# A change to a kernel

A Trainium2 kernel in raw Bass for eight cores. Each change is traced through the code before it is run; then its result is given, and at the end why.

## The inputs

From the reference program:

~~~python
D_MODEL = 1024
BATCH = 8
SEQ = 2048
DEPTH = 1
CTX_LEN = 256
GRID_W = 64
CHUNK = 64
EPS = 1e-6
RET_HEADS = 4
RET_DK = 256
RET_DV = 512
RET_QK = RET_HEADS * RET_DK
RET_V = RET_HEADS * RET_DV
ROPE_THETA = 10000.0
ROPE_FREQS = RET_DK // 4
SSD_INNER = 2 * D_MODEL
SSD_HEADDIM = 64
SSD_HEADS = SSD_INNER // SSD_HEADDIM
SSD_GROUPS = 8
SSD_HPG = SSD_HEADS // SSD_GROUPS
SSD_STATE = 128
SSD_BC = SSD_GROUPS * SSD_STATE
SSD_CONV_W = 5
SSD_CONV_DIM = SSD_INNER + 2 * SSD_BC
SSD_NORM_GROUP = SSD_INNER // SSD_GROUPS
N_BRANCH = 2
IN_SIZES = (RET_QK, RET_QK, RET_V, RET_V, SSD_INNER, SSD_CONV_DIM, 2 * SSD_HEADS, N_BRANCH * D_MODEL)
IN_OFFSETS = tuple(int(o) for o in np.cumsum(IN_SIZES)[:-1])
IN_DIM = int(sum(IN_SIZES))
def setup_inputs(seed: int = 0) -> dict:
    key = jax.random.key(seed)
    ks = jax.random.split(key, 20)
    nrm = lambda k, shape, scale: jax.random.normal(k, shape, jnp.float32) * scale
    x = nrm(ks[0], (BATCH, SEQ, D_MODEL), 1.0)
    c = nrm(ks[1], (BATCH, D_MODEL), 1.0)
    ctx = nrm(ks[2], (BATCH, CTX_LEN, D_MODEL), 1.0)
    c_ctx = nrm(ks[3], (D_MODEL,), 1.0)
    w_mod = nrm(ks[4], (DEPTH, D_MODEL, 3 * D_MODEL), 0.5 * D_MODEL ** -0.5)
    b_mod = nrm(ks[5], (DEPTH, 3 * D_MODEL), 0.02)
    norm_pre_w = 1.0 + nrm(ks[6], (DEPTH, D_MODEL), 0.02)
    norm_post_w = 1.0 + nrm(ks[7], (DEPTH, D_MODEL), 0.02)
    w_in = nrm(ks[8], (DEPTH, D_MODEL, IN_DIM), D_MODEL ** -0.5)
    gamma0 = 1.0 - 2.0 ** (-5.0 - np.arange(RET_HEADS))
    ret_decay = (jnp.asarray(np.log(gamma0 / (1.0 - gamma0)), jnp.float32)[None, None, :]
                 + nrm(ks[9], (DEPTH, 2, RET_HEADS), 0.1))
    ret_gn_w = 1.0 + nrm(ks[10], (DEPTH, RET_V), 0.02)
    ssd_conv_w = nrm(ks[11], (DEPTH, SSD_CONV_W, SSD_CONV_DIM), SSD_CONV_W ** -0.5)
    ssd_conv_b = nrm(ks[12], (DEPTH, SSD_CONV_DIM), 0.02)
    dt0 = jnp.exp(jax.random.uniform(ks[13], (DEPTH, 2, SSD_HEADS), jnp.float32,
                                     float(np.log(1e-3)), float(np.log(1e-1))))
    ssd_dt_bias = dt0 + jnp.log(-jnp.expm1(-dt0))
    ssd_a_log = jnp.log(jax.random.uniform(ks[14], (DEPTH, 2, SSD_HEADS), jnp.float32, 1.0, 16.0))
    ssd_D = 1.0 + nrm(ks[15], (DEPTH, SSD_HEADS), 0.1)
    ssd_norm_w = 1.0 + nrm(ks[16], (DEPTH, SSD_INNER), 0.02)
    w_ret_o = nrm(ks[17], (DEPTH, RET_V, D_MODEL), RET_V ** -0.5)
    w_ssd_o = nrm(ks[18], (DEPTH, SSD_INNER, D_MODEL), SSD_INNER ** -0.5)
    w_out = nrm(ks[19], (DEPTH, D_MODEL, D_MODEL), D_MODEL ** -0.5)
    return {'x': x, 'c': c, 'ctx': ctx, 'c_ctx': c_ctx, 'w_mod': w_mod, 'b_mod': b_mod,
            'norm_pre_w': norm_pre_w, 'norm_post_w': norm_post_w, 'w_in': w_in,
            'ret_decay': ret_decay, 'ret_gn_w': ret_gn_w, 'ssd_conv_w': ssd_conv_w,
            'ssd_conv_b': ssd_conv_b, 'ssd_dt_bias': ssd_dt_bias, 'ssd_a_log': ssd_a_log,
            'ssd_D': ssd_D, 'ssd_norm_w': ssd_norm_w, 'w_ret_o': w_ret_o, 'w_ssd_o': w_ssd_o,
            'w_out': w_out}
~~~

## The kernel

This version passes the check below. Parts that the changes do not touch are left out, as marked.

~~~python
import numpy as np
import ml_dtypes
from contextlib import ExitStack
import concourse.bass as bass
import concourse.mybir as mybir
from concourse.bass_utils import run_bass_kernel_spmd
F32 = mybir.dt.float32
BF16 = mybir.dt.bfloat16
AF = mybir.ActivationFunctionType
ALU = mybir.AluOpType
EPS = 1e-6
NTOK = 2304
NCTX = 256
NLAT = 2048
V_NPW, V_BMOD, V_CONVW, V_CONVB, V_GNW, V_SNW, V_D, V_DTB, V_AL, NV = 0, 8, 32, 192, 224, 240, 256, 272, 273, 274
R_NPOST, R_BG, R_D, R_DTB, R_ALOG, R_RDEC, NR = 0, 1024, 2048, 2080, 2144, 2208, 2216
RS = 2048
def order(keys):
    return {k: i + 1 for i, k in enumerate(keys)}
def build_program():
    nc = bass.Bass("TRN2", target_bir_lowering=False)
    def din(name, shape, dt=F32):
        return nc.dram_tensor(name, list(shape), dt, kind="ExternalInput").ap()
    x_d = din("x", [NLAT, 1024])
# ... lines 25 to 43 left out
    yrT_d = nc.dram_tensor("yrT_scr", [2048, NLAT], BF16, kind="Internal").ap()
# ... lines 45 to 48 left out
    ysT_d = nc.dram_tensor("ysT_scr", [2048, NLAT], BF16, kind="Internal").ap()
    w_in_v = w_in_d.rearrange("(kc p) n -> p kc n", p=128)
    w_mod_v = w_mod_d.rearrange("(kc p) n -> p kc n", p=128)
    w_out_v = w_out_d.rearrange("(kc p) n -> p kc n", p=128)
    w_o_v = [w_ret_o_d.rearrange("(kc p) n -> p kc n", p=128), w_ssd_o_d.rearrange("(kc p) n -> p kc n", p=128)]
    with ExitStack() as st:
        def sb(name, shape, dt, stack=st):
            return stack.enter_context(nc.sbuf_tensor(name, list(shape), dt))
        def sem(name):
            return st.enter_context(nc.semaphore(name))
        ps_all = st.enter_context(nc.psum_tensor("ps_all", [128, 4096], F32))
        def bank(i, n=1):
            return ps_all[:, i * 512:(i + n) * 512]
        hT = sb("hT", [128, 8, NTOK], BF16)
        vecs = sb("vecs_s", [128, NV], F32)
# ... lines 64 to 74 left out
        with ExitStack() as ph:
# ... lines 76 to 107 left out
            def sync_0(e):
                for dst, src in ((vecs, vecs_d), (identb, identb_d), (swapb, swapb_d), (ropec, ropec_d)):
                    e.dma_start(out=dst[:], in_=src[:, :]).then_inc(s_const, 16)
# ... lines 111 to 117 left out
                for t in range(18):
                    if t >= 3:
                        e.wait_ge(s_xb, t - 2)
                    src = ctx_d[t * 128:(t + 1) * 128, :] if t < 2 else x_d[(t - 2) * 128:(t - 1) * 128, :]
                    e.dma_start(out=xt0[t % 3][:], in_=src).then_inc(s_xt[t % 3], 16)
# ... lines 123 to 138 left out
            def vector_0(e):
# ... lines 140 to 145 left out
                e.tensor_tensor(out=modv[:], in0=ps_mod.rearrange("p (a b) -> p a b", b=2),
                                in1=vecs[:, V_BMOD:V_BMOD + 24].unsqueeze(2).broadcast_to([128, 24, 2]), op=ALU.add).then_inc(s_modv, 1)
                e.wait_ge(s_modv, 1)
                e.scalar_tensor_tensor(out=sc1[:], in0=modv[:, 8:16, :], scalar=1.0,
                                       in1=vecs[:, V_NPW:V_NPW + 8].unsqueeze(2).broadcast_to([128, 8, 2]),
                                       op0=ALU.add, op1=ALU.mult).then_inc(s_modv, 1)
                e.tensor_copy(out=shf[:], in_=modv[:, 0:8, :]).then_inc(s_modv, 1)
                e.tensor_tensor(out=Gt0[:], in0=ps_gate, in1=rowsb[:, 1024:2048], op=ALU.add).then_inc(s_gt, 1)
                e.wait_ge(s_gt, 1)
                e.tensor_tensor(out=Gt0[:], in0=Gt0[:], in1=rowsb[:, 0:1024], op=ALU.mult).then_inc(s_gt, 1)
                e.wait_ge(s_modv, 3)
                for t in range(18):
# ... lines 158 to 163 left out
                    e.tensor_scalar(out=xb0[t % 2][:], in0=xt0[t % 3][:], scalar1=rs0[:, t:t + 1], scalar2=None, op0=ALU.mult).then_inc(s_xb, 1)
# ... lines 165 to 200 left out
        s_yst = [sem("s_yst%d" % i) for i in range(2)]
        with ExitStack() as ph:
            wst = [sb("wstR%d" % i, [128, 8, 256], F32, ph) for i in range(2)]
            wbf = [sb("wbfR%d" % i, [128, 8, 256], BF16, ph) for i in range(3)]
            KT = sb("KT", [128, 2, NTOK], BF16, ph)
            QT = sb("QT", [128, 2, NLAT], BF16, ph)
# ... lines 207 to 238 left out
            s_wst = [sem("s_wstR%d" % i) for i in range(2)]
# ... lines 240 to 303 left out
            def sync_R(e):
                def load(h, u):
                    n = N_UNIT[h, u] - 1
                    if n >= 2:
                        e.wait_ge(s_cast, n - 1)
                    c0 = unit_col(h, u)
                    e.dma_start(out=wst[n % 2][:], in_=w_in_v[:, :, c0:c0 + 256]).then_inc(s_wst[n % 2], 16)
# ... lines 311 to 313 left out
                for h in range(4):
# ... lines 315 to 319 left out
                    for c in range(8):
                        n = 8 * h + c
                        e.wait_ge(s_yc, n + 1)
                        dst = yrT_d[h * 512:(h + 1) * 512, 256 * c:256 * c + 256].rearrange("(fc p) t -> p fc t", p=128)
                        e.dma_start(out=dst, in_=yT[n % 2][:]).then_inc(s_yst[n % 2], 16)
                for i in range(2):
                    e.wait_ge(s_yst[i], 16 * 16)
                end_phase(e, 2)
            def scalar_R(e):
# ... lines 329 to 341 left out
                def cast(h, u):
                    n = N_UNIT[h, u] - 1
                    e.wait_ge(s_wst[n % 2], 16 * (n // 2 + 1))
                    if n >= 3:
                        e.wait_ge(s_psp, UNIT_END[n - 3])
                    e.activation(out=wbf[n % 3][:], in_=wst[n % 2][:], func=AF.Copy).then_inc(s_cast, 1)
                def state_copy(h, d, j):
                    n = 16 * h + 8 * d + j
                    e.wait_ge(s_up, n + 1)
                    if d == 0:
                        dst = Sb[:, 7 - j, :]
                    else:
                        dst = Sf[j % 2][:]
                        if 8 * h + j >= 2:
                            e.wait_ge(s_y, 2 * (8 * h + j - 1))
                    e.activation(out=dst, in_=S32[d][:], func=AF.Copy).then_inc(s_scp, 1)
                def key_evac(h, j):
# ... lines 359 to 361 left out
                    for p in range(2):
                        ins = e.activation(out=Ktm[0][:, t0 + p:t0 + n:2, :], in_=pst[:, 0:n * 256].rearrange("p (t i) -> p t i", i=256)[:, p:n:2, :],
                                           func=AF.Copy, scale=t_kd[0][p])
                    ins.then_inc(s_kf, 1)
                def evac(h, u, done):
                    if unit_of(u) not in done:
                        done.add(unit_of(u))
                        cast(h, unit_of(u))
                    bk = PSP[USES.index(u) % 5]
                    e.wait_ge(s_psp, N_PSP[(h,) + u])
                    if u[0] == "s1" and u[3] < 0:
                        e.activation(out=KT[:, u[2], 0:256], in_=bank(bk)[:, 0:256], func=AF.Copy).then_inc(s_pa, 1)
                    elif u[0] == "s1":
# ... lines 375 to 377 left out
                        e.activation(out=xsb[n % 3][:], in_=bank(bk), func=AF.Copy, scale=1.0 if u[1] == "k" else 1.0 / 16.0).then_inc(s_pa, 1)
                    elif u[0] == "v":
                        e.activation(out=Vt[:, u[2], u[1] * 256:(u[1] + 1) * 256], in_=bank(bk)[:, 0:256], func=AF.Copy).then_inc(s_pa, 1)
# ... lines 381 to 383 left out
                for h in range(4):
# ... lines 385 to 390 left out
                    for m in MIX:
                        if m == "g":
                            evac(h, next(gs), done)
                        elif m[0] == "t":
# ... lines 395 to 397 left out
                    for c in range(10):
# ... lines 399 to 413 left out
                        if c >= 2:
                            n = 8 * h + c - 2
                            e.wait_ge(s_trR, n + 1)
                            if n >= 2:
                                e.wait_ge(s_yst[n % 2], 16 * (n // 2))
                            e.activation(out=yT[n % 2][:].rearrange("p f (q i) -> p q f i", q=2),
                                         in_=pst[:, 0:1024].rearrange("p (q f i) -> p q f i", q=2, f=4), func=AF.Copy).then_inc(s_yc, 1)
                end_phase(e, 2)
            def vector_R(e):
                def update(h, d, j):
# ... lines 424 to 434 left out
                    else:
                        e.scalar_tensor_tensor(out=S32[d][:], in0=S32[d][:], scalar=t_g[d], in1=psd, op0=ALU.mult, op1=ALU.add).then_inc(s_up, 1)
                def key_evac(h, j):
                    e.wait_ge(s_kf, 5 * h + j + 1)
                    t0, n = KGRP[j]
                    for p in range(2):
                        ins = e.tensor_scalar(out=Ktm[1][:, t0 + p:t0 + n:2, :], in0=pst[:, 0:n * 256].rearrange("p (t i) -> p t i", i=256)[:, p:n:2, :],
                                              scalar1=t_kd[1][p], scalar2=None, op0=ALU.mult)
                    ins.then_inc(s_kb, 1)
                for h in range(4):
                    e.wait_ge(s_t1a, h + 1)
                    e.scalar_tensor_tensor(out=tab[:, 0:512], in0=rtab[:, 0:512], scalar=nlg[:, h:h + 1], in1=tab[:, 0:512],
                                           op0=ALU.mult, op1=ALU.max).then_inc(s_tmx, 1)
                    for i, u in enumerate(KQ):
                        if u[0] == "s1" and u[3] < 0:
                            continue
# ... lines 451 to 454 left out
                        if u[0] == "s1":
# ... lines 456 to 458 left out
                            e.scalar_tensor_tensor(out=v3(rt[2 * (n % 2)][:]), in0=v3(bank(bk)), scalar=1.0 if kind == "k" else 1.0 / 16.0,
                                                   in1=cosb[dc][:, crow, :], op0=ALU.mult, op1=ALU.mult).then_inc(s_pd, 1)
                        else:
                            e.wait_ge(s_psp, N_PSP[(h,) + u])
                            e.tensor_tensor(out=v3(rt[2 * (n % 2) + 1][:]), in0=v3(bank(bk)), in1=sinb[dc][:, crow, :], op=ALU.mult).then_inc(s_pd, 1)
                    e.wait_ge(s_tab, h + 1)
                    for m in MIX:
                        if m[0] == "t":
                            key_evac(h, int(m[1]))
                        elif m[0] == "s":
                            update(h, 0, int(m[1]))
                    e.wait_ge(s_rope, 16 * (h + 1))
                    for c in range(9):
                        if c < 8:
# ... lines 473 to 477 left out
                            e.tensor_tensor(out=M[n % 2][:], in0=bank(6).rearrange("p (k i) -> p k i", k=2), in1=t_mask, op=ALU.mult).then_inc(s_mask, 1)
                            e.tensor_tensor(out=Qf[n % 2][:], in0=QT[:, :, 256 * c:256 * c + 256], in1=t_row[0].unsqueeze(1).broadcast_to([128, 2, 256]),
                                            op=ALU.mult).then_inc(s_qf, 1)
                        if c >= 1:
# ... lines 482 to 494 left out
                            for qt in range(2):
                                sl = 2 * (n % 2) + qt
                                e.wait_ge(s_rc, 2 * n + qt + 1)
                                e.scalar_tensor_tensor(out=nmr[:, sl:sl + 1], in0=mv[:, sl, 0:1], scalar=-1.0, in1=rstd[:, sl:sl + 1],
                                                       op0=ALU.mult, op1=ALU.mult).then_inc(s_nm, 1)
                end_phase(e, 2)
            def tensor_R(e):
                def project(h, u, done):
# ... lines 503 to 510 left out
                    elif h >= 1:
# ... lines 512 to 520 left out
                    if unit_of(u) not in done:
                        done.add(unit_of(u))
                        e.wait_ge(s_cast, un + 1)
                    for kc in range(8):
                        if u[0] == "s1":
                            t0, n = (0, 256) if u[3] < 0 else (256 + u[3] * 512, 512)
                            ins = e.matmul(bank(bk)[:, 0:n], lhsT=wv[:, kc, u[2] * 128:(u[2] + 1) * 128], rhs=hT[:, kc, t0:t0 + n],
                                           start=(kc == 0), stop=(kc == 7))
                        else:
                            ins = e.matmul(bank(bk)[:, 0:256], lhsT=hT[:, kc, u[2] * 128:(u[2] + 1) * 128], rhs=wv[:, kc, :],
                                           start=(kc == 0), stop=(kc == 7))
# ... lines 532 to 566 left out
                for h in range(4):
# ... lines 568 to 571 left out
                    for m in MIX:
                        if m == "g":
                            project(h, next(gs), done)
                        elif m[0] == "t":
# ... lines 576 to 615 left out
            def gpsimd_R(e):
                for h in range(4):
                    for x in ROT:
# ... lines 619 to 621 left out
                        dst = KT[:, dc, 256 + qb * 512:256 + (qb + 1) * 512] if kind == "k" else QT[:, dc, qb * 512:(qb + 1) * 512]
                        e.tensor_tensor(out=dst, in0=rt[2 * (n % 2)][:], in1=rt[2 * (n % 2) + 1][:], op=ALU.add).then_inc(s_rope, 1)
                    e.wait_ge(s_rope, 16 * (h + 1))
                    e.wait_ge(s_tab, h + 1)
                    for c in range(9):
                        if c < 8:
# ... lines 628 to 630 left out
                            e.tensor_tensor(out=Qb[n % 2][:], in0=QT[:, :, 256 * c:256 * c + 256], in1=t_row[1].unsqueeze(1).broadcast_to([128, 2, 256]),
                                            op=ALU.mult).then_inc(s_qb, 1)
                        if c >= 1:
                            n = 8 * h + c - 1
                            for qt in range(2):
                                e.wait_ge(s_yn, 2 * n + qt + 1)
                                if n >= 2:
                                    e.wait_ge(s_trR, n - 1)
                                e.tensor_tensor(out=yg[2 * (n % 2) + qt][:], in0=yn[qt][:], in1=Gs[:, 2 * (c - 1) + qt, :], op=ALU.mult).then_inc(s_yg, 1)
                end_phase(e, 2)
            sync_R(nc.sync)
            scalar_R(nc.scalar)
# ... lines 643 to 650 stand in the diff
            identf = sb("identf_s", [64, 64], F32, ph)
            msk = sb("msk", [64, NTOK], F32, ph)
            dt = sb("dt", [64, NTOK], F32, ph)
            av = sb("av", [64, NTOK], F32, ph)
            cum = sb("cum", [64, NTOK], F32, ph)
            nl = sb("nl", [64, NTOK], F32, ph)
            wt = sb("wt", [64, NTOK], F32, ph)
            rest = [sb("rest%d" % i, [64, NTOK], F32, ph) for i in range(2)]
            hi = [[sb("hi%d_%d" % (i, k), [64, NTOK], BF16, ph) for k in range(3)] for i in range(2)]
            ec = sb("ec", [64, NLAT], BF16, ph)
            tot = sb("tot", [64, 17], F32, ph)
            ets = sb("ets", [64, 16], F32, ph)
# ... lines 663 to 692 left out
            def sync_D(e):
                e.dma_start(out=wdtf[:], in_=w_in_v[:, :, 12288:12352]).then_inc(s_wdt, 16)
# ... lines 695 to 699 left out
                e.dma_start(out=etp[:], in_=et_d.rearrange("a s -> (a s)").unsqueeze(0).partition_broadcast(128)).then_inc(s_etp, 16)
# ... lines 701 to 709 left out
            def scalar_D(e):
                e.activation(out=aexp[:], in_=vecs[0:64, V_AL:V_AL + 1], func=AF.Exp).then_inc(s_aexp, 1)
                e.wait_ge(s_wdt, 16)
                e.activation(out=wdt[:], in_=wdtf[:], func=AF.Copy).then_inc(s_wdtc, 1)
                for b in range(5):
                    t0, n = (0, 256) if b == 0 else (256 + (b - 1) * 512, 512)
                    e.wait_ge(s_dtp, b + 1)
                    e.activation(out=dt[:, t0:t0 + n], in_=bank(b)[0:64, 0:n], func=AF.Exp, bias=vecs[0:64, V_DTB:V_DTB + 1]).then_inc(s_dte, 1)
# ... lines 718 to 728 left out
                e.activation(out=hi[0][0][:], in_=cum[:], func=AF.Copy).then_inc(s_hi, 1)
# ... lines 730 to 732 left out
                e.activation(out=hi[1][0][:], in_=nl[:], func=AF.Copy).then_inc(s_hi, 1)
                for i in range(2):
                    e.wait_ge(s_r1, i + 1)
                    e.activation(out=hi[i][1][:], in_=rest[i][:], func=AF.Copy).then_inc(s_mid, 1)
                for j in range(3):
                    e.wait_ge(s_wtr, j + 1)
                    e.activation(out=wall[:, 6 * j:6 * j + 6, :], in_=bank(5 + j)[:, 0:384].rearrange("p (t q) -> p t q", q=64),
                                 func=AF.Copy).then_inc(s_wtc, 1)
                end_phase(e, 3)
            def vector_D(e):
# ... lines 743 to 746 left out
                e.tensor_scalar(out=av[:], in0=dt[:], scalar1=aexp[:, 0:1], scalar2=-1.0, op0=ALU.mult, op1=ALU.mult).then_inc(s_av, 1)
                e.wait_ge(s_av, 1)
                e.wait_ge(s_cD, 32)
                e.tensor_tensor_scan(out=cum[:], data0=msk[:], data1=av[:], initial=0.0, op0=ALU.mult, op1=ALU.add).then_inc(s_scan, 1)
# ... lines 751 to 758 left out
                e.tensor_tensor(out=cum[32:64, :], in0=cum[32:64, :], in1=av[32:64, :], op=ALU.add).then_inc(s_cum, 1)
# ... lines 760 to 763 left out
                e.tensor_tensor(out=wt[:, 0:NCTX], in0=tot[:, 0:1].broadcast_to([64, NCTX]), in1=nl[:, 0:NCTX], op=ALU.add).then_inc(s_wsum, 1)
                e.tensor_tensor(out=lat(wt), in0=tot[:, 1:17].unsqueeze(2).broadcast_to([64, 16, 128]), in1=lat(nl), op=ALU.add).then_inc(s_wsum, 1)
# ... lines 766 to 772 left out
            def tensor_D(e):
                e.wait_ge(s_wdtc, 1)
                for b in range(5):
                    t0, n = (0, 256) if b == 0 else (256 + (b - 1) * 512, 512)
                    for kc in range(8):
                        ins = e.matmul(bank(b)[0:64, 0:n], lhsT=wdt[:, kc, :], rhs=hT[:, kc, t0:t0 + n], start=(kc == 0), stop=(kc == 7))
# ... lines 779 to 794 left out
        s_yd = [sem("sS_yd%d" % k) for k in range(2)]
        with ExitStack() as ph:
            wst = sb("wstS", [128, 8, 128], F32, ph)
# ... lines 798 to 801 left out
            BT = sb("BT", [128, 2308], BF16, ph)
# ... lines 803 to 821 left out
            etv = etp[:].rearrange("p (d g h s) -> p d g h s", d=2, g=8, h=4)
            b5b = bank(5).bitcast(BF16)
            s_cS = sem("sS_cS")
            s_wst = sem("sS_wstS")
# ... lines 826 to 836 left out
            s_add = sem("sS_add")
            s_scp = sem("sS_scpS")
            s_sg = [sem("sS_sg%d" % i) for i in range(2)]
# ... lines 840 to 860 left out
            N_PP = order(PP)
# ... lines 862 to 864 left out
            N_U = order(UNITS)
# ... lines 866 to 878 left out
            N_B5 = order(B5)
# ... lines 880 to 894 left out
            def sync_S(e):
                def wload(u):
# ... lines 897 to 900 left out
                    e.dma_start(out=wst[:], in_=w_in_v[:, :, c0:c0 + 128]).then_inc(s_wst, 16)
                def segload(g, b):
# ... lines 903 to 905 left out
                    for d in range(2):
                        h0 = 32 * d + 4 * g
                        e.dma_start(out=segt[n % 2][32 * d:32 * d + 3, 512:2560].rearrange("p (h t) -> p h t", h=4),
                                    in_=rr_d[0, :, h0:h0 + 4, b * 512:(b + 1) * 512]).then_inc(s_sg[n % 2], 16)
                        for k in range(3):
                            e.dma_start(out=segt[n % 2][32 * d + 3 + 4 * k:32 * d + 7 + 4 * k, 0:512],
                                        in_=rr_d[1, k, h0:h0 + 4, b * 512:(b + 1) * 512]).then_inc(s_sg[n % 2], 16)
# ... lines 913 to 920 left out
                def store(g, b):
                    for k in range(2):
                        e.wait_ge(s_yo, 8 * g + 2 * b + k + 1)
                        e.dma_start(out=ysT_d[g * 256 + k * 128:g * 256 + (k + 1) * 128, b * 512:(b + 1) * 512], in_=yo[k][:]).then_inc(s_yd[k], 16)
# ... lines 925 to 967 left out
                for k in range(2):
                    e.wait_ge(s_yd[k], 16 * 32)
                end_phase(e, 4)
            def scalar_S(e):
                def cast(u):
                    n = N_U[u] - 1
                    e.wait_ge(s_wst, 16 * (n + 1))
                    if n >= 3:
                        e.wait_ge(s_pp, U_END[UNITS[n - 3]])
                    e.activation(out=wbf[n % 3][:], in_=wst[:], func=AF.Copy).then_inc(s_cast, 1)
                def raw_evac(x):
# ... lines 979 to 986 left out
                    e.activation(out=raw[k % 2][:, r0:r0 + w], in_=bank(6 + (n - 1) % 2)[:, 0:w], func=AF.Copy).then_inc(s_pev, 1)
# ... lines 988 to 993 left out
                def conv_silu(g, k):
# ... lines 995 to 1005 left out
                    else:
                        dst = BT if k == 2 else xsT[g % 2][k]
                        e.activation(out=dst[:], in_=acc[:], func=AF.Silu, bias=bias).then_inc(s_xs, 1)
                def tr_evac(g, k, i):
# ... lines 1010 to 1014 left out
                    dst = B_tm[:, 6 * i:6 * i + 6, :] if k == 2 else xs_tm[g % 2][:, 6 * i:6 * i + 6, k * 128:(k + 1) * 128]
                    e.activation(out=dst, in_=b5b[:, 0:768].rearrange("p (a b) -> p a b", b=128), func=AF.Copy).then_inc(s_b5r, 1)
# ... lines 1017 to 1028 left out
                def state_copy(g, s):
                    e.wait_ge(s_add, 16 * g + s + 1)
                    if g >= 1:
                        e.wait_ge(s_y, 16 * g)
                    e.activation(out=S_st[:, s:32 - s:31 - 2 * s, :], in_=S32[s % 2][:].rearrange("p (d q) -> p d q", d=2), func=AF.Copy).then_inc(s_scp, 1)
# ... lines 1034 to 1060 left out
                for g in range(8):
# ... lines 1062 to 1083 left out
                    for c in range(16):
# ... lines 1085 to 1090 left out
                        if g < 7:
                            if c < 14:
                                raw_evac(l_list(g)[c])
                            if c in (2, 6):
                                cast((g + 1, 2 + (c - 2) // 4))
                            if c in (11, 14):
                                cast((g + 1, "z%d" % ((c - 11) // 3)))
# ... lines 1098 to 1106 left out
            def vector_S(e):
                def tap(g, k, kk):
                    n = 5 * (4 * g + k) + kk
                    lo = 260 if k == 3 else 0
                    src = raw[k % 2][:, lo + kk:2308 + kk]
                    wk = vecs[:, V_CONVW + kk * 32 + chan(g, k):V_CONVW + kk * 32 + chan(g, k) + 1]
                    if kk == 0:
# ... lines 1114 to 1116 left out
                        e.tensor_scalar(out=acc[:, lo:], in0=src, scalar1=wk, scalar2=None, op0=ALU.mult).then_inc(s_tap, 1)
                    else:
                        e.wait_ge(s_tap, n)
                        e.scalar_tensor_tensor(out=acc[:, lo:], in0=src, scalar=wk, in1=acc[:, lo:], op0=ALU.mult, op1=ALU.add).then_inc(s_tap, 1)
                def chain(g, s):
                    n = 16 * g + s
                    dst = S32[s % 2][:]
# ... lines 1124 to 1126 left out
                    if s == 0:
                        e.wait_ge(s_st, n + 1)
                        e.tensor_copy(out=dst, in_=ds).then_inc(s_add, 1)
                        return
                    e.wait_ge(s_add, n)
                    e.tensor_tensor(out=dst.rearrange("p (d h q) -> p d h q", d=2, h=4), in0=S32[1 - s % 2][:].rearrange("p (d h q) -> p d h q", d=2, h=4),
                                    in1=etv[:, :, g, :, s].unsqueeze(3).broadcast_to([128, 2, 4, 64]), op=ALU.mult).then_inc(s_mul, 1)
                    e.wait_ge(s_mul, 15 * g + s)
                    e.wait_ge(s_st, n + 1)
                    e.tensor_tensor(out=dst, in0=dst, in1=ds, op=ALU.add).then_inc(s_add, 1)
                def mask(g, c):
# ... lines 1138 to 1143 left out
                    e.tensor_tensor(out=Ms[c % 2][:], in0=sc.unsqueeze(1).broadcast_to([128, 8, 128]),
                                    in1=Dec[c % 2][:].rearrange("p (a i) -> p a i", i=128), op=ALU.mult).then_inc(s_m, 1)
                def carry(g, c):
# ... lines 1147 to 1151 left out
                    e.tensor_tensor(out=Cs[c % 2][:], in0=CT[:, 260 + c * 128:388 + c * 128].unsqueeze(1).broadcast_to([128, 8, 128]),
                                    in1=Eb[n % 2][:], op=ALU.mult).then_inc(s_cs, 1)
                def skip_term(g, b):
# ... lines 1155 to 1157 left out
                    for k in range(2):
                        e.scalar_tensor_tensor(out=tt[k][:], in0=xsT[g % 2][k][:, 260 + b * 512:772 + b * 512], scalar=vecs[:, V_D + 2 * g + k:V_D + 2 * g + k + 1],
                                               in1=bank(k), op0=ALU.mult, op1=ALU.add).then_inc(s_stt, 1)
                def normed(g, b):
                    e.wait_ge(s_rst, 4 * g + b + 1)
                    for k in range(2):
                        if 4 * g + b >= 1:
                            e.wait_ge(s_yd[k], 16 * (4 * g + b))
                        e.tensor_tensor(out=yo[k][:], in0=tt[k][:], in1=rst[:], op=ALU.mult).then_inc(s_yo, 1)
# ... lines 1167 to 1195 left out
            def tensor_S(e):
                def proj(x):
# ... lines 1198 to 1205 left out
                    for kc in range(8):
                        ins = e.matmul(bank(6 + (n - 1) % 2)[:, 0:cnt], lhsT=w[:, kc, :], rhs=hT[:, kc, t0:t0 + cnt], start=(kc == 0), stop=(kc == 7))
                    ins.then_inc(s_pp, 1)
                def tr(g, k, i):
# ... lines 1210 to 1213 left out
                    src = BT if k == 2 else xsT[g % 2][k]
                    for j in range(6):
                        t = 6 * i + j
                        u0 = t * 128 if t < 2 else 260 + (t - 2) * 128
                        ins = e.transpose(b5b[:, j * 128:(j + 1) * 128], src[:, u0:u0 + 128], identb[:])
# ... lines 1219 to 1225 left out
                def state(g, s):
# ... lines 1227 to 1234 left out
                    if s >= 4:
                        e.wait_ge(s_add, n - 3)
# ... lines 1237 to 1241 left out
                def seg(g, c):
# ... lines 1243 to 1247 left out
                    if c == 0:
                        e.wait_ge(s_add, 16 * (g + 1))
                    if c % 4 == 0:
                        e.wait_ge(s_sg[b % 2], 128 * (b // 2 + 1))
                    st = segt[b % 2]
                    for d in range(2):
                        e.matmul(bank(2 + d).rearrange("p (h i) -> p h i", h=4), lhsT=identb[:], rhs=negm[:, d:d + 1, :].broadcast_to([128, 4, 128]),
                                 start=True, stop=False)
                        ins = e.matmul(bank(2 + d).rearrange("p (h i) -> p h i", h=4), lhsT=st[32 * d:32 * d + 32, i0:i0 + 128],
                                       rhs=st[32 * d:32 * d + 32, 512:2560].rearrange("p (h t) -> p h t", h=4)[:, :, i0:i0 + 128], start=False, stop=True)
# ... lines 1258 to 1266 left out
                def out(g, c):
# ... lines 1268 to 1272 left out
                    elif c % 4 == 0:
# ... lines 1274 to 1327 left out
            def gpsimd_S(e):
# ... lines 1329 to 1333 left out
                def gate(g, b):
                    for k in range(2):
                        e.wait_ge(s_stt, 8 * g + 2 * b + k + 1)
                        e.wait_ge(s_pev, N_PP[g, "z", 7])
                        e.tensor_tensor(out=tt[k][:], in0=tt[k][:], in1=szT[:, k, b * 512:(b + 1) * 512], op=ALU.mult).then_inc(s_gz, 1)
                def scaled(g, u):
# ... lines 1340 to 1345 left out
                    for d in range(2):
                        t = step_tiles(u)[d]
                        ins = e.tensor_tensor(out=xw[:, n % 4, d, :].rearrange("p (h q) -> p h q", h=4), in0=xs_tm[g % 2][:, t, :].rearrange("p (h q) -> p h q", h=4),
                                              in1=wall[:, t, 32 * d + 4 * g:32 * d + 4 * g + 4].unsqueeze(2).broadcast_to([128, 4, 64]), op=ALU.mult)
# ... lines 1350 to 1354 left out
                        gate(g - 1, 3)
                    for u in range(4, 17):
                        scaled(g, u)
                    for b in range(3):
                        gate(g, b)
                    if g < 7:
                        for u in range(4):
                            scaled(g + 1, u)
                gate(7, 3)
                end_phase(e, 4)
            sync_S(nc.sync)
            scalar_S(nc.scalar)
# ... lines 1367 to 1390 stand in the diff
            s_mm = sem("s_mm")
            s_mT = sem("s_mT")
            s_po = sem("s_po")
            s_ssF = sem("s_ssF")
            s_sum = sem("s_sum")
            s_rtF = sem("s_rtF")
            s_rcF = sem("s_rcF")
            s_oF = sem("s_oF")
# ... lines 1399 to 1448 stand in the diff
                e.wait_ge(s_add, 16)
                e.dma_start(out=out_d[15 * 128:16 * 128, :], in_=oF[1][:]).then_inc(s_out[1], 16)
                for i in range(2):
# ... lines 1452 to 1478 stand in the diff
                        e.wait_ge(s_sum, t)
                    for half in range(2):
                        ins = e.activation(out=junkF[:, half, :], in_=bank(4 + 2 * (t % 2) + half), func=AF.Square, accum_out=ssf[:, half:half + 1])
                    ins.then_inc(s_ssF, 1)
                    e.wait_ge(s_sum, t + 1)
                    if t >= 1:
                        e.wait_ge(s_oF, t)
# ... lines 1486 to 1504 stand in the diff
                    e.tensor_tensor(out=ssf[:, 2:3], in0=ssf[:, 0:1], in1=ssf[:, 1:2], op=ALU.add).then_inc(s_sum, 1)
                    e.wait_ge(s_rtF, t + 1)
                    e.reciprocal(out=ssf[:, 3:4], in_=ssf[:, 3:4]).then_inc(s_rcF, 1)
# ... lines 1508 to 1572 stand in the diff
            vector_F(nc.vector)
            tensor_F(nc.tensor)
            gpsimd_F(nc.gpsimd)
    return nc
def host_constants():
    bf = ml_dtypes.bfloat16
    identb = np.eye(128, dtype=np.float32).astype(bf)
    swap = np.zeros((128, 128), np.float32)
    for m in range(64):
        swap[m + 64, m] = 1.0
        swap[m, m + 64] = 1.0
    swapb = swap.astype(bf)
    inv_freq = (10000.0 ** (-np.arange(64, dtype=np.float32) / 64.0)).astype(np.float32)
# ... lines 1586 to 1589 left out
    a0 = (rows[None, :] * fr[:, None]).astype(np.float32)
    a1 = (cols[None, :] * fr[:, None]).astype(np.float32)
    ropec = np.concatenate([np.cos(a0), np.cos(a1), np.sin(a0) * sign[:, None], np.sin(a1) * sign[:, None]], axis=1).astype(np.float32)
# ... lines 1593 to 1613 left out
def host_inputs(inputs):
# ... lines 1615 to 1618 left out
    vecs = np.concatenate([
# ... lines 1620 to 1623 left out
    assert vecs.shape == (128, NV)
# ... lines 1625 to 1629 left out
    shared = dict(
        w_mod=np.ascontiguousarray(inputs["w_mod"][0], f), w_in=np.ascontiguousarray(inputs["w_in"][0], f),
        w_ret_o=np.ascontiguousarray(inputs["w_ret_o"][0], f), w_ssd_o=np.ascontiguousarray(inputs["w_ssd_o"][0], f),
        w_out=np.ascontiguousarray(inputs["w_out"][0], f), vecs=vecs, rows=rows)
# ... lines 1634 to 1647 left out
~~~

## The check

Each version is built for the chip and then run in the instruction-level simulator with its race detector on. The run must end, and the outputs must be finite and agree with the reference within bounds. A version can fail by a data race, a semaphore race, a deadlock, NaN or inf, wrong values, a read of memory that it has not written, or a refusal by the build. The simulator fills memory that was never written with NaN and refuses most reads of bytes that still belong to an earlier tile. The race detector takes semaphore waits and drains, with what follows from them, as order. Queue order serves between TensorE's matmuls and transposes, except in the row-tile case below; on another engine it does not order a compute instruction's write after an earlier compute instruction's read, whatever the distance. It also counts as data races, when nothing orders them, two engines on one PSUM bank and 32-partition quadrant, reads included; two matmuls from different row tiles of one tiling mode into one bank and quadrant; and two Pool instructions in which different Q7 cores both read or both write the same 16 partitions, the cores being counted from each operand's start partition. A wait on an engine's compute instruction covers its earlier compute instructions. Most reads of SBUF or PSUM bytes last written under another tensor's name are refused, padding included.

## Change 1, to the kernel above

~~~diff
--- before.py
+++ after.py
@@ -643,8 +643,9 @@
             vector_R(nc.vector)
             tensor_R(nc.tensor)
             gpsimd_R(nc.gpsimd)
-        wall = sb("wall", [128, 18, 64], F32)
-        etp = sb("etp", [128, 1024], F32)
+        tabs = st.enter_context(ExitStack())
+        wall = sb("wall", [128, 18, 64], F32, tabs)
+        etp = sb("etp", [128, 1024], F32, tabs)
         with ExitStack() as ph:
             wdtf = sb("wdtf", [128, 8, 64], F32, ph)
             wdt = sb("wdt", [128, 8, 64], BF16, ph)
@@ -1367,24 +1368,26 @@
             vector_S(nc.vector)
             tensor_S(nc.tensor)
             gpsimd_S(nc.gpsimd)
+        tabs.close()
         with ExitStack() as ph:
             mT = sb("mT", [128, 8, NLAT], BF16, ph)
-            wA = sb("wA", [128, 16, 1024], BF16, ph)
-            wG = sb("wG", [128, 8, 1024], BF16, ph)
-            yblk = [sb("yblk%d" % i, [128, 16, 512], BF16, ph) for i in range(2)]
+            yb = [sb("yb%d" % i, [128, 16, 512], BF16, ph) for i in range(4)]
+            wA = [sb("wA%d" % i, [128, 16, 128], BF16, ph) for i in range(3)]
+            wG = [sb("wG%d" % i, [128, 8, 128], BF16, ph) for i in range(3)]
+            wO = sb("wO", [128, 8, 1024], BF16, ph)
+            wst = [sb("wstF%d" % i, [128, 8, 128], F32, ph) for i in range(3)]
             sg = [sb("sg%d" % i, [128, 512], F32, ph) for i in range(2)]
             tm = [sb("tm%d" % i, [128, 512], F32, ph) for i in range(2)]
-            xF = [sb("xF%d" % i, [128, 1024], F32, ph) for i in range(2)]
+            xF = [wA[i][:].rearrange("p a b -> p (a b)").bitcast(F32) for i in range(2)]
             oF = [sb("oF%d" % i, [128, 1024], F32, ph) for i in range(2)]
-            junkF = sb("junkF", [128, 2, 512], BF16, ph)
+            junkF = wG[0][:].rearrange("p a b -> p (a b)").rearrange("p (h q) -> p h q", h=2)
             ssf = sb("ssf", [128, 4], F32, ph)
             Gt = sb("Gt", [128, 1024], F32, ph)
-            wst = [sb("wstF%d" % i, [128, 8, 256], F32, ph) for i in range(2)]
-            s_wst = [sem("s_wstF%d" % i) for i in range(2)]
+            s_wst = [sem("s_wstF%d" % i) for i in range(3)]
             s_gtl = sem("s_gtl")
             s_wA = sem("s_wA")
             s_wG = sem("s_wG")
-            s_yb = [sem("s_yb%d" % i) for i in range(2)]
+            s_yb = [sem("s_yb%d" % i) for i in range(4)]
             s_pA = sem("s_pA")
             s_pG = sem("s_pG")
             s_sg = sem("s_sg")
@@ -1399,50 +1402,61 @@
             s_add = sem("s_add")
             s_xF = [sem("s_xF%d" % i) for i in range(2)]
             s_out = [sem("s_out%d" % i) for i in range(2)]
-            PIECES = [(br, cu, what) for br in range(2) for cu in range(4) for what in ("a0", "a1", "g")] + [(2, cu, "o") for cu in range(4)]
+            PIECES = [(br, fo, what) for br in range(2) for fo in range(8) for what in (("a0", "a1", "g") if br == 0 else ("a0", "a1", "g", "o"))]
+            IDX = [(br, fo, tb) for br in range(2) for fo in range(8) for tb in range(4)]
+            N_IDX = order(IDX)
+            N_P = order(PIECES)
             N_WA = order(p for p in PIECES if p[2][0] == "a")
             N_WG = order(p for p in PIECES if p[2][0] != "a")
-            IDX = [(br, tb, fo) for br in range(2) for tb in range(4) for fo in range(8)]
-            N_IDX = order(IDX)
-            def cast_done(e, p):
-                if p in N_WA:
-                    e.wait_ge(s_wA, N_WA[p])
-                else:
-                    e.wait_ge(s_wG, N_WG[p])
             def sync_F(e):
-                def load(n):
-                    br, cu, what = PIECES[n]
-                    if n >= 2:
-                        cast_done(e, PIECES[n - 2])
-                    if what == "g":
-                        src = w_in_v[:, :, 12352 + br * 1024 + cu * 256:12352 + br * 1024 + cu * 256 + 256]
-                    elif what == "o":
-                        src = w_out_v[:, :, cu * 256:(cu + 1) * 256]
-                    else:
-                        src = w_o_v[br][:, int(what[1]) * 8:int(what[1]) * 8 + 8, cu * 256:(cu + 1) * 256]
-                    e.dma_start(out=wst[n % 2][:], in_=src).then_inc(s_wst[n % 2], 16)
+                def load(br, fo):
+                    for p in PIECES:
+                        if p[0:2] != (br, fo):
+                            continue
+                        n = N_P[p] - 1
+                        if n >= 3:
+                            q = PIECES[n - 3]
+                            if q[2][0] == "a":
+                                e.wait_ge(s_wA, N_WA[q])
+                            else:
+                                e.wait_ge(s_wG, N_WG[q])
+                        what = p[2]
+                        if what == "g":
+                            src = w_in_v[:, :, 12352 + br * 1024 + fo * 128:12352 + br * 1024 + fo * 128 + 128]
+                        elif what == "o":
+                            src = w_out_v[:, :, fo * 128:(fo + 1) * 128]
+                        else:
+                            src = w_o_v[br][:, int(what[1]) * 8:int(what[1]) * 8 + 8, fo * 128:(fo + 1) * 128]
+                        e.dma_start(out=wst[n % 3][:], in_=src).then_inc(s_wst[n % 3], 16)
+                def yload(br, tb):
+                    if br == 1:
+                        e.wait_ge(s_pA, N_IDX[0, 7, tb])
+                    scr = yrT_d if br == 0 else ysT_d
+                    e.dma_start(out=yb[tb][:], in_=scr[:, tb * 512:(tb + 1) * 512].rearrange("(kc p) t -> p kc t", p=128)).then_inc(s_yb[tb], 16)
+                for i in range(2):
+                    e.wait_ge(s_yst[i], 16 * 16)
+                for k in range(2):
+                    e.wait_ge(s_yd[k], 16 * 32)
+                load(0, 0)
+                yload(0, 0)
+                yload(0, 1)
+                load(0, 1)
+                yload(0, 2)
+                yload(0, 3)
                 e.dma_start(out=Gt[:], in_=gt_d[0:1, :].partition_broadcast(128)).then_inc(s_gtl, 16)
-                for br in range(2):
-                    for n in range(12 * br, 12 * br + 12):
-                        load(n)
-                    if br == 0:
-                        for i in range(2):
-                            e.wait_ge(s_yst[i], 16 * 16)
-                    else:
-                        for k in range(2):
-                            e.wait_ge(s_yd[k], 16 * 32)
-                    scr = yrT_d if br == 0 else ysT_d
-                    for tb in range(4):
-                        k = 4 * br + tb
-                        if k >= 2:
-                            e.wait_ge(s_pA, 8 * (k - 1))
-                        e.dma_start(out=yblk[k % 2][:], in_=scr[:, tb * 512:(tb + 1) * 512].rearrange("(kc p) t -> p kc t", p=128)).then_inc(s_yb[k % 2], 16)
-                for n in range(24, 28):
-                    load(n)
+                for fo in range(2, 8):
+                    load(0, fo)
+                load(1, 0)
+                load(1, 1)
+                for tb in range(4):
+                    yload(1, tb)
+                for fo in range(2, 8):
+                    load(1, fo)
+                e.wait_ge(s_pA, 64)
                 for t in range(16):
                     if t >= 2:
                         e.wait_ge(s_add, t - 1)
-                    e.dma_start(out=xF[t % 2][:], in_=x_d[t * 128:(t + 1) * 128, :]).then_inc(s_xF[t % 2], 16)
+                    e.dma_start(out=xF[t % 2], in_=x_d[t * 128:(t + 1) * 128, :]).then_inc(s_xF[t % 2], 16)
                     if t >= 1:
                         e.wait_ge(s_add, t)
                         e.dma_start(out=out_d[(t - 1) * 128:t * 128, :], in_=oF[(t - 1) % 2][:]).then_inc(s_out[(t - 1) % 2], 16)
@@ -1452,27 +1466,30 @@
                     e.wait_ge(s_out[i], 16 * 8)
                 end_phase(e, 5)
             def scalar_F(e):
-                def cast(n):
-                    br, cu, what = PIECES[n]
-                    e.wait_ge(s_wst[n % 2], 16 * (n // 2 + 1))
-                    if br == 1:
-                        e.wait_ge(s_pG, 32)
-                    if what == "o":
-                        e.wait_ge(s_pA, 64)
-                    dst = wG[:, :, cu * 256:(cu + 1) * 256] if what == "g" else wA[:, 0:8, cu * 256:(cu + 1) * 256]
-                    e.activation(out=dst, in_=wst[n % 2][:], func=AF.Copy).then_inc(s_wG, 1)
-                for br in range(2):
-                    for cu in range(4):
-                        cast(12 * br + 3 * cu + 2)
-                    for tb in range(4):
-                        for fo in range(8):
-                            n = N_IDX[br, tb, fo]
-                            e.wait_ge(s_pG, n)
-                            if n >= 3:
-                                e.wait_ge(s_mm, n - 2)
-                            e.activation(out=sg[n % 2][:], in_=bank(2 + fo % 2), func=AF.Sigmoid).then_inc(s_sg, 1)
-                for n in range(24, 28):
-                    cast(n)
+                def cast(br, fo):
+                    for p in PIECES:
+                        if p[0:2] != (br, fo) or p[2][0] == "a":
+                            continue
+                        n = N_P[p] - 1
+                        m = 8 * br + fo
+                        e.wait_ge(s_wst[n % 3], 16 * (n // 3 + 1))
+                        if p[2] == "g":
+                            if m >= 3:
+                                e.wait_ge(s_pG, 4 * (m - 2))
+                            e.activation(out=wG[m % 3][:], in_=wst[n % 3][:], func=AF.Copy).then_inc(s_wG, 1)
+                        else:
+                            e.activation(out=wO[:, :, fo * 128:(fo + 1) * 128], in_=wst[n % 3][:], func=AF.Copy).then_inc(s_wG, 1)
+                cast(0, 0)
+                cast(0, 1)
+                for (br, fo, tb) in IDX:
+                    n = N_IDX[br, fo, tb]
+                    m = 8 * br + fo
+                    if tb == 3 and m + 2 < 16:
+                        cast((m + 2) // 8, (m + 2) % 8)
+                    e.wait_ge(s_pG, n)
+                    if n >= 3:
+                        e.wait_ge(s_mm, n - 2)
+                    e.activation(out=sg[n % 2][:], in_=bank(2 + n % 2), func=AF.Sigmoid).then_inc(s_sg, 1)
                 for t in range(16):
                     e.wait_ge(s_po, t + 1)
                     if t >= 1:
@@ -1486,19 +1503,18 @@
                     e.activation(out=ssf[:, 3:4], in_=ssf[:, 2:3], func=AF.Sqrt, scale=1.0 / 1024.0, bias=EPS).then_inc(s_rtF, 1)
                 end_phase(e, 5)
             def vector_F(e):
-                for br in range(2):
-                    for tb in range(4):
-                        for fo in range(8):
-                            n = N_IDX[br, tb, fo]
-                            e.wait_ge(s_pA, n)
-                            e.wait_ge(s_sg, n)
-                            if br == 0:
-                                dst = mT[:, fo, tb * 512:(tb + 1) * 512]
-                            else:
-                                dst = tm[n % 2][:]
-                                if n >= 35:
-                                    e.wait_ge(s_mT, n - 34)
-                            e.tensor_tensor(out=dst, in0=bank(fo % 2), in1=sg[n % 2][:], op=ALU.mult).then_inc(s_mm, 1)
+                for (br, fo, tb) in IDX:
+                    n = N_IDX[br, fo, tb]
+                    e.wait_ge(s_pA, n)
+                    e.wait_ge(s_sg, n)
+                    if br == 0:
+                        dst = mT[:, fo, tb * 512:(tb + 1) * 512]
+                    else:
+                        dst = tm[n % 2][:]
+                        if n >= 35:
+                            e.wait_ge(s_mT, n - 34)
+                    e.tensor_tensor(out=dst, in0=bank(n % 2), in1=sg[n % 2][:], op=ALU.mult).then_inc(s_mm, 1)
+                e.wait_ge(s_gtl, 16)
                 for t in range(16):
                     po = bank(4 + 2 * (t % 2), 2)
                     e.wait_ge(s_ssF, t + 1)
@@ -1508,65 +1524,66 @@
                     e.wait_ge(s_rcF, t + 1)
                     if t >= 2:
                         e.wait_ge(s_out[t % 2], 16 * (t // 2))
-                    if t == 0:
-                        e.wait_ge(s_gtl, 16)
                     e.scalar_tensor_tensor(out=oF[t % 2][:], in0=po, scalar=ssf[:, 3:4], in1=Gt[:], op0=ALU.mult, op1=ALU.mult).then_inc(s_oF, 1)
                 end_phase(e, 5)
             def tensor_F(e):
-                for br in range(2):
-                    for tb in range(4):
-                        k = 4 * br + tb
-                        e.wait_ge(s_yb[k % 2], 16 * (k // 2 + 1))
-                        for fo in range(8):
-                            n = N_IDX[br, tb, fo]
-                            if tb == 0:
-                                e.wait_ge(s_wA, N_WA[br, fo // 2, "a1"])
-                                e.wait_ge(s_wG, N_WG[br, fo // 2, "g"])
-                            if n >= 3:
-                                e.wait_ge(s_mm, n - 2)
-                            for kc in range(16):
-                                ins = e.matmul(bank(fo % 2), lhsT=wA[:, kc, fo * 128:(fo + 1) * 128], rhs=yblk[k % 2][:, kc, :], start=(kc == 0), stop=(kc == 15))
-                            ins.then_inc(s_pA, 1)
-                            for kc in range(8):
-                                ins = e.matmul(bank(2 + fo % 2), lhsT=wG[:, kc, fo * 128:(fo + 1) * 128], rhs=hT[:, kc, 256 + tb * 512:256 + (tb + 1) * 512],
-                                               start=(kc == 0), stop=(kc == 7))
-                            ins.then_inc(s_pG, 1)
+                for (br, fo, tb) in IDX:
+                    n = N_IDX[br, fo, tb]
+                    m = 8 * br + fo
+                    if tb == 0:
+                        e.wait_ge(s_wA, N_WA[br, fo, "a1"])
+                        e.wait_ge(s_wG, N_WG[br, fo, "g"])
+                    if fo == 0:
+                        e.wait_ge(s_yb[tb], 16 * (br + 1))
+                    if n >= 3:
+                        e.wait_ge(s_mm, n - 2)
+                    for kc in range(8):
+                        ins = e.matmul(bank(2 + n % 2), lhsT=wG[m % 3][:, kc, :], rhs=hT[:, kc, 256 + tb * 512:256 + (tb + 1) * 512], start=(kc == 0), stop=(kc == 7))
+                    ins.then_inc(s_pG, 1)
+                    for kc in range(16):
+                        ins = e.matmul(bank(n % 2), lhsT=wA[m % 3][:, kc, :], rhs=yb[tb][:, kc, :], start=(kc == 0), stop=(kc == 15))
+                    ins.then_inc(s_pA, 1)
                 for t in range(16):
                     po = bank(4 + 2 * (t % 2), 2)
                     if t == 0:
-                        e.wait_ge(s_wG, 12)
-                    e.wait_ge(s_mT, 8 * (t // 4) + 8)
+                        e.wait_ge(s_wG, N_WG[1, 7, "o"])
+                    if t % 4 == 0:
+                        e.wait_ge(s_mT, 29 + t // 4)
                     if t >= 2:
                         e.wait_ge(s_oF, t - 1)
                     for half in range(2):
                         for kc in range(8):
-                            ins = e.matmul(po[:, half * 512:(half + 1) * 512], lhsT=mT[:, kc, t * 128:(t + 1) * 128], rhs=wA[:, kc, half * 512:(half + 1) * 512],
+                            ins = e.matmul(po[:, half * 512:(half + 1) * 512], lhsT=mT[:, kc, t * 128:(t + 1) * 128], rhs=wO[:, kc, half * 512:(half + 1) * 512],
                                            start=(kc == 0), stop=(kc == 7))
                     ins.then_inc(s_po, 1)
                 end_phase(e, 5)
             def gpsimd_F(e):
-                for br in range(2):
+                def cast(br, fo):
+                    m = 8 * br + fo
                     scol = V_GNW if br == 0 else V_SNW
-                    for cu in range(4):
-                        for kh in range(2):
-                            n = 12 * br + 3 * cu + kh
-                            e.wait_ge(s_wst[n % 2], 16 * (n // 2 + 1))
-                            if br == 1:
-                                e.wait_ge(s_pA, 32)
-                            for kc in range(8):
-                                ins = e.tensor_scalar(out=wA[:, kh * 8 + kc, cu * 256:(cu + 1) * 256], in0=wst[n % 2][:, kc, :],
-                                                      scalar1=vecs[:, scol + kh * 8 + kc:scol + kh * 8 + kc + 1], scalar2=0.0, op0=ALU.mult, op1=ALU.add)
-                            ins.then_inc(s_wA, 1)
-                for tb in range(4):
-                    for fo in range(8):
-                        n = N_IDX[1, tb, fo]
+                    for kh in range(2):
+                        n = N_P[br, fo, "a%d" % kh] - 1
+                        e.wait_ge(s_wst[n % 3], 16 * (n // 3 + 1))
+                        if m >= 3:
+                            e.wait_ge(s_pA, 4 * (m - 2))
+                        for kc in range(8):
+                            ins = e.tensor_scalar(out=wA[m % 3][:, kh * 8 + kc, :], in0=wst[n % 3][:, kc, :],
+                                                  scalar1=vecs[:, scol + kh * 8 + kc:scol + kh * 8 + kc + 1], scalar2=0.0, op0=ALU.mult, op1=ALU.add)
+                        ins.then_inc(s_wA, 1)
+                for m in range(10):
+                    cast(m // 8, m % 8)
+                for fo in range(8):
+                    for tb in range(4):
+                        n = N_IDX[1, fo, tb]
                         e.wait_ge(s_mm, n)
                         dst = mT[:, fo, tb * 512:(tb + 1) * 512]
                         e.tensor_tensor(out=dst, in0=dst, in1=tm[n % 2][:], op=ALU.add).then_inc(s_mT, 1)
+                        if tb == 1 and fo + 2 < 8:
+                            cast(1, fo + 2)
                 for t in range(16):
                     e.wait_ge(s_oF, t + 1)
                     e.wait_ge(s_xF[t % 2], 16 * (t // 2 + 1))
-                    e.tensor_tensor(out=oF[t % 2][:], in0=oF[t % 2][:], in1=xF[t % 2][:], op=ALU.add).then_inc(s_add, 1)
+                    e.tensor_tensor(out=oF[t % 2][:], in0=oF[t % 2][:], in1=xF[t % 2], op=ALU.add).then_inc(s_add, 1)
                 end_phase(e, 5)
             sync_F(nc.sync)
             scalar_F(nc.scalar)
~~~

### Trace

1. The diff, hunk by hunk.
 - `wall` and `etp` move from `st` to a nested stack `tabs`.
 - `tabs.close()` follows phase S. The F buffers are recut: four `yb`, three `wA` and three `wG` column slots, `wO`, three `wst`. `xF` and `junkF` become views of `wA[0..1]` and `wG[0]`. `s_wst` grows to 3 and `s_yb` to 4.
 - `PIECES`/`IDX` become fo-major (56 pieces, 64 indices); `sync_F` is rewritten.
 - `scalar_F` casts two columns ahead and uses bank `2 + n % 2`.
 - `vector_F` uses `bank(n % 2)`; its `s_gtl` wait moves ahead of the t loop.
 - `tensor_F` issues the gate matmuls first and projects out with `wO`. `gpsimd_F` interleaves casts and adds.

2. Space and lifetime. Per partition, F now holds mT 32768, yb 65536, wA 12288, wG 6144, wO 16384, wst 12288, sg 4096, tm 4096, oF 8192, ssf 16, Gt 4096: 165904 bytes. Before, it held 161808 with 8704 of `wall` and `etp` still live. The total falls by 4608. `tabs` is entered in `st` and closed after phase S's stack, so frees stay in reverse order on the printed lines; a second exit by `st` finds it empty. No F line names `wall` or `etp`.

3. Views. `wA[i]` is 16*128 = 2048 bf16, contiguous, so `bitcast(F32)` gives [128, 1024], the shape of an `x_d` row tile. `wG[0]` is 1024 bf16, seen as [128, 2, 512]; `accum_out` still goes to `ssf`. All are SBUF operands for DMA, Pool and ScalarE. The bytes keep the names `wA0`, `wA1` and `wG0`, and each is rewritten before being read.

4. Do the views overwrite live weights? Sync does `e.wait_ge(s_pA, 64)` before the first `xF` load, so every read of `wA` is finished. The writes by Pool precede those reads through `s_wA`. `junkF` is written after `s_po >= 1`; that matmul follows the m = 15 gate matmuls, the last users of `wG[0]`. The Trainium skill, in "TensorE: Matmul & The Clock Gate", states that MATMULs start and complete in program order. Both aliases close.

5. `wst` slots. Loads run in `PIECES` order, n = 0..55. Load n waits for the cast of n-3 in the same slot: n = 3 on `N_WA` = 1, n = 5 on `s_wG` = 1, n = 31 ("o" of m = 9) on the a0 cast of m = 9. Pool alone increments `s_wA`, in order a0, a1; ScalarE alone increments `s_wG`, g for br 0 then g, o for br 1, matching both order tables. A cast waits `16 * (n // 3 + 1)`, and the slot's next DMA is issued only after that cast. Only one DMA is therefore in flight per semaphore, as the Trainium skill's "DMA: Bandwidth & Descriptors" asks. No semaphore race follows.

6. Weight slots. Column m reuses slot m % 3 after column m-3. Columns 0..m-3 give 4*(m-2) increments, exactly the waits on `s_pG` and `s_pA`: m = 3 waits 4, m = 9 waits 28, m = 15 waits 52. The PE at tb = 0 waits `N_WA[br, fo, "a1"]` and the g count; for (1, 0) these are 18 and 9. These stay valid for the other three tb, since overwriting needs the whole column done.

7. `yb`. PE waits `s_yb[tb] >= 16` at (0, 0, tb) and 32 at (1, 0, tb). The second load waits `N_IDX[0, 7, tb]` = 29 + tb, the last branch-0 use of that block. Both scratch arrays are complete by the sync waits 256 and 512.

8. PSUM. n = 1 uses banks 1 and 3, n = 2 banks 0 and 2, n = 3 banks 1 and 3 after `s_mm >= 1`. Vector's op n waits `s_sg >= n` and `s_pA >= n`, so `s_mm` also proves the sigmoid read over. Issuing the gate first does not weaken this, because the wait precedes both groups. At n = 64, `s_mm >= 62` guards banks 0 and 2. The output uses banks 4 to 7, guarded by `s_oF`. `sg` is guarded by `s_mm >= n-2`.

9. Deadlock early? Loads 0..2 have no waits. Loads 3..5 need the m = 0 casts, which need only DMA. Load 8 needs g of m = 1, cast up front. Load 11 needs g of m = 2, cast at (m = 0, tb = 3) after three sigmoids; the PE has its m = 0 operands and `yb[3]`'s load is ahead of load 6 in sync. Pool's a0 cast of m = 3 needs `s_pA >= 4`, with no Pool add involved. No cycle forms.

10. Deadlock at the branch change? Load 31 needs Pool's m = 9 a0 cast, hence `s_pA >= 28`, columns 0..6. Those columns' weights come from earlier loads. ScalarE at (7, tb 3) waits for loads 30 and 31 having already issued sigmoid 31. `yload(1, 3)` needs `s_pA` 32; PE's n = 32 needs `s_mm >= 30`, covered by sigmoid 30. Then the PE's (1, 0) finds its data.

11. Deadlock in branch 1? After add (fo, 1), Pool casts fo+2, needing `s_pA >= 4*(8 + fo)`: column 7+fo complete, true by then. Its a1 load waits the g cast of fo+1, issued at (column 7+fo, tb 3). That scalar cast also waits "o" of fo+1, whose load waits Pool's a0 of fo+1, issued after add (fo-1, 1). Each edge points back. While Pool casts, vector (fo, 2) and (fo, 3) wait `s_mT` 4fo+1 and 4fo+2, already reached. At fo = 5 the cast is column 15, the last; fo = 6 and 7 cast none.

12. `mT` and `tm`. Pool add (1, fo, tb) waits `s_mm >= n`, after vector's branch-0 write. Reuse of `tm` at n waits `s_mT >= n-34`, the add of n-2. Could the out projection start before all fo of a block are added? Adds are fo-major, so block tb ends at 28 + tb + 1, and the wait is `29 + t // 4`. At t = 0, 29 covers (7, 0) and earlier adds; at t = 12, 32 covers all. Correct.

13. Output. `N_WG[1, 7, "o"]` is 8 + 16 = 24, all `wO` columns. `s_gtl` is waited once before any use of `Gt`. `xF` reload waits `s_add >= t-1`, and `oF` still waits `s_out`. The `end_phase` body is left out.

14. The riskiest new access is the `x_d` load into `wA`, closed by `e.wait_ge(s_pA, 64)`; next is the fo-major sum, closed by `29 + t // 4`. The printed lines leave no unordered access, short count or cycle, so the forecast is a pass.

Verdict before the run: it passes the check (chance of passing: 92 in 100).

### Result

The version passed the check. It also gave the right result on a Trainium2 chip.

## Why change 1 passed

A near version deadlocked:

~~~text
DeadlockException: Deadlock detected!
simulate(): machine quiescent with 5 timeline(s) still parked — deadlock:
  Core 0: PL waits for DVE, DVE waits for ACT, ACT waits for SP, SP waits for PL.
  Core 0: PL is stuck at I-24853 (EventSemaphore, just before kernel.py:1580): s_mm (Sem224) is 33 and must be >= 34. DVE I-22508 (TensorTensor, kernel.py:1516) would add 1, but comes 1 instruction after I-22507, where DVE is stuck; 30 more instructions would add to it.
[cut]
~~~

From that version to this one:

~~~diff
--- before.py
+++ after.py
@@ -1485,5 +1485,5 @@
                     n = N_IDX[br, fo, tb]
                     m = 8 * br + fo
-                    if tb == 1 and m + 2 < 16:
+                    if tb == 3 and m + 2 < 16:
                         cast((m + 2) // 8, (m + 2) % 8)
                     e.wait_ge(s_pG, n)
~~~

The tightest place is the ring of casts in branch 1, where ScalarE, Sync and Pool each wait on the next. The "o" piece of column `(1, 2)` is load 35. Its guard is piece 32, "a0" of `(1, 2)`, which Pool casts only after its add at `tb == 1`. That add waits `e.wait_ge(s_mm, n)` with n = 34.

With `if tb == 3 and m + 2 < 16:` ScalarE has issued sigmoids 33 to 35 before it waits for load 35. Vector can then reach op 34, Pool adds and casts "a0", Sync issues load 35, and ScalarE goes on. Later columns repeat this.

With `tb == 1` ScalarE enters `cast(1, 2)` before sigmoid 34. The message matches: Pool is stuck with `s_mm` at 33 needing 34, Vector waits for ScalarE, ScalarE for Sync, Sync for Pool. Op 34 is the next to add, and 30 remain up to 64. Likely Sync is held at `s_wA >= 21`; the message does not print that wait. Columns 6 and 7 escape, since Pool casts m = 8 and 9 before its first add.

The rule comes from the code: a cast issued ahead of a sigmoid must not need a Pool step that needs that sigmoid.

The trace in hindsight. The forecast was right. Step 11 decided it: it places the scalar cast at "(column 7+fo, tb 3)", follows the "o" load to Pool's "a0" cast, and places that cast "after add (fo-1, 1)", the same column two blocks earlier. That is the edge the near version reverses. Steps 9 and 10 cover the start and the branch change, where Pool's casts run before any add. The run settles the doubts on the `wA` and `wG` views, the slot counts and the fo-major wait `29 + t // 4`; the chip also gave the right result. Step 2 on stack order and step 13 on `end_phase` rested partly on left-out lines.

To carry over. When weight loads share staging slots and two engines cast them in turn, trace each early cast through the slot's previous user to the compute step behind it. Check that this step does not need an instruction queued after the cast on the same engine.
